# A change to a kernel

A Trainium2 kernel in raw Bass. Each change is traced through the code before it is run; then its result is given, and at the end why.

## The inputs

From the reference program:

~~~python
D_MODEL = 2048
BATCH = 1
SEQ = 256
DEPTH = 2
Q_BLOCK = 128
ROPE_THETA = 500000.0
ROPE_FRACTION_DENOM = 4
NORM_EPS = 1e-6
A_HEADS = 4
A_QK_DIM = 64
A_V_DIM = 128
B_HEADS = 4
B_HEAD_DIM = 128
IDX_HEADS = 8
IDX_DIM = 64
IDX_TOPK_MAX = 256
C_HEADS = 8
C_NOPE_DIM = 128
C_ROPE_DIM = 64
C_QK_DIM = C_NOPE_DIM + C_ROPE_DIM
C_V_DIM = 128
C_KV_RANK = 512
N_BRANCHES = 3
A_OUT = A_HEADS * A_V_DIM
B_OUT = B_HEADS * B_HEAD_DIM
C_OUT = C_HEADS * C_V_DIM
MIX_WIDTH = A_OUT + B_OUT + C_OUT
IN_WIDTHS = (
    A_HEADS * 2 * A_QK_DIM,
    A_HEADS * 2 * A_QK_DIM,
    A_OUT,
    B_HEADS * B_HEAD_DIM,
    B_HEAD_DIM,
    B_HEAD_DIM,
    IDX_HEADS * IDX_DIM,
    IDX_DIM,
    IDX_HEADS,
    C_HEADS * C_QK_DIM,
    C_KV_RANK,
    C_ROPE_DIM,
    N_BRANCHES * D_MODEL,
)
IN_WIDTH = sum(IN_WIDTHS)
D_FF = ((8 * D_MODEL + 3 * 256 - 1) // (3 * 256)) * 256
kernel_name = 'hybrid_gated_diff_dsa_mla_block'
_drawn_inputs = setup_inputs
def setup_inputs(seed: int = 0) -> dict:
    key = jax.random.key(seed)
    ks = jax.random.split(key, 20)
    def nrm(k, shape, scale):
        return jax.random.normal(k, shape, jnp.float32) * scale
    def gain(k, n):
        return 1.0 + 0.02 * jax.random.normal(k, (DEPTH, n), jnp.float32)
    return {
        'x': nrm(ks[0], (BATCH, SEQ, D_MODEL), 1.0),
        'attn_norm': gain(ks[1], D_MODEL),
        'w_in': nrm(ks[2], (DEPTH, D_MODEL, IN_WIDTH), D_MODEL ** -0.5),
        'a_q_norm': gain(ks[3], A_QK_DIM),
        'a_k_norm': gain(ks[4], A_QK_DIM),
        'a_lambda': nrm(ks[5], (DEPTH, 4, A_QK_DIM), 0.1),
        'a_sub_norm': gain(ks[6], A_V_DIM),
        'b_q_norm': gain(ks[7], B_HEAD_DIM),
        'b_k_norm': gain(ks[8], B_HEAD_DIM),
        'idx_k_norm': gain(ks[9], IDX_DIM),
        'c_q_norm': gain(ks[10], C_QK_DIM),
        'c_kv_norm': gain(ks[11], C_KV_RANK),
        'w_kv_b': nrm(ks[12], (DEPTH, C_KV_RANK, C_HEADS * (C_NOPE_DIM + C_V_DIM)), C_KV_RANK ** -0.5),
        'c_k_norm': gain(ks[13], C_QK_DIM),
        'w_branch': nrm(ks[14], (DEPTH, MIX_WIDTH, D_MODEL), MIX_WIDTH ** -0.5),
        'w_out': nrm(ks[15], (DEPTH, D_MODEL, D_MODEL), D_MODEL ** -0.5),
        'ffn_norm': gain(ks[16], D_MODEL),
        'w_gate_up': nrm(ks[17], (DEPTH, D_MODEL, 2 * D_FF), D_MODEL ** -0.5),
        'w_down': nrm(ks[18], (DEPTH, D_FF, D_MODEL), D_FF ** -0.5),
    }
def setup_inputs(seed=0):
    import zlib
    import numpy as np
    out = dict(_drawn_inputs(seed))
    spreads = {}
    factors = {'attn_norm': 3.419,
     'a_q_norm': 8.0,
     'a_k_norm': 8.0,
     'a_sub_norm': 7.711,
     'b_q_norm': 8.0,
     'b_k_norm': 8.0,
     'idx_k_norm': 6.831,
     'c_q_norm': 8.0,
     'c_kv_norm': 8.0,
     'c_k_norm': 8.0,
     'ffn_norm': 2.701}
    for name, (base, spread) in spreads.items():
        noise = np.random.default_rng([zlib.crc32(name.encode()), seed]).standard_normal(out[name].shape)
        drawn = base * np.exp(spread * noise) if base else spread * noise
        out[name] = __import__('jax').numpy.asarray(drawn.astype(out[name].dtype))
    for name, factor in factors.items():
        out[name] = (out[name] * factor).astype(out[name].dtype)
    return out
~~~

## The kernel

This version passes the check below. Parts that the changes do not touch are left out, as marked.

~~~python
import math
from contextlib import ExitStack, contextmanager
import numpy as np
import concourse.bass as bass
from concourse import mybir
from concourse.alu_op_type import AluOpType as ALU
F32 = mybir.dt.float32
F32R = mybir.dt.float32r
ACT = mybir.ActivationFunctionType
AX = mybir.AxisListType.X
ds = bass.ds
P = 128
SEQ, D, DEPTH = 256, 2048, 2
NT = SEQ // P
KT = D // P
A_HEADS, A_QK, A_V = 4, 64, 128
B_HEADS, B_DIM = 4, 128
I_HEADS, I_DIM = 8, 64
C_HEADS, C_NOPE, C_ROPE, C_V, C_RANK = 8, 128, 64, 128, 512
C_QK = C_NOPE + C_ROPE
# ... lines 21 to 26 left out
AQ, AK, AV, BQ, BK, BV, IQ, IK, IW, CQ, CKV, CKR, GATES = [sum(W_COLS[:n]) for n in range(len(W_COLS) + 1)]
N = 512
KU = 2
RING = 4
# ... lines 31 to 50 left out
KEYS = 3 * P
# ... lines 52 to 55 left out
ROPE_AT = {"a": 0, "b": 2 * ROT["a"], "c": 2 * (ROT["a"] + ROT["b"])}
# ... lines 57 to 59 left out
GA, _, _, _, GSUB, GBQ, GBK, GIK, GCQ, GCK, G_W = [sum(w for _, w in GAINS[:n]) for n in range(len(GAINS) + 1)]
def rope_table():
    pos = np.arange(SEQ, dtype=np.float32)
    out = []
    for rot in ROT.values():
        half = rot // 2
        inv = (np.float32(THETA) ** (-np.arange(half, dtype=np.float32) * np.float32(2.0) / np.float32(rot)))
# ... lines 67 to 69 left out
class Steps:
    def __init__(self, eng, sem, mark):
        self.eng, self.sem, self.mark, self.base, self.n = eng, sem, mark, 0, 0
    def hold(self):
        self.eng.sem_inc(self.mark, 1)
    def __call__(self, ins, wait=True):
        self.n += 1
        ins.then_inc(self.sem, 1)
        if wait:
            self.eng.wait_ge(self.sem, self.base + self.n)
    @contextmanager
    def turn(self, i, count, stride):
# ... lines 82 to 85 left out
        self.eng.sem_inc(self.sem, stride - self.n)
        self.base, self.n = base, n + count * stride
def hybrid_trunk(nc, x, attn_norm, w_in, a_q_norm, a_k_norm, a_lambda, a_sub_norm, b_q_norm, b_k_norm,
# ... lines 89 to 92 left out
    gate_store = nc.dram_tensor("gate_store", (DEPTH * NG, P, NT * N), F32, kind="Internal").ap()
    with ExitStack() as ctx:
        def sb(name, shape, dt=F32):
            return ctx.enter_context(nc.sbuf_tensor(name, shape, dt))
        def sem(name):
            return ctx.enter_context(nc.semaphore(name))
        acc = ctx.enter_context(nc.psum_tensor("acc", [P, 8, 512], F32))
        xs = sb("xs", [P, NT, D])
        opa = [sb("opa_hi", [P, KT, SEQ], F32R), sb("opa_lo", [P, KT, SEQ], F32R)]
        opb = [sb("opb_hi", [P, KT, SEQ], F32R), sb("opb_lo", [P, KT, SEQ], F32R)]
        raw = sb("w_raw", [P, RING, KU, N])
        w_hi = sb("w_hi", [P, RING, KU, N], F32R)
        w_lo = sb("w_lo", [P, RING, KU, N], F32R)
# ... lines 106 to 108 left out
        small = sb("small", [P, 4096])
# ... lines 110 to 112 left out
        ident = sb("ident", [P, P])
        causal = sb("causal", [P, KEYS])
        gcol = sb("gcol", [P, 72])
        gnow = sb("gnow", [P, 2 * KT + 4])
# ... lines 117 to 120 left out
        root_sb = sb("root_sb", [P, 48])
        lam = sb("lam", [P, 8])
        laminit = sb("laminit", [P, DEPTH, 2])
# ... lines 124 to 136 left out
        hid_t = arena[:, 0:4 * NF * SEQ].rearrange("p (k s) -> p k s", k=4 * NF)
        lamb = small[:, 3840:4096].rearrange("p (f d) -> p f d", f=4)
        def part(a, n):
            return small[:, a:a + n]
        qk_n, qk_r = part(0, 512), part(512, 512)
        iq_t, bq_t, ik_t = part(1024, SEQ), part(1280, SEQ), part(1536, SEQ)
        ik_rows = part(1792, NT * P).rearrange("p (t n) -> p t n", t=NT)
        rope_q = part(2048, 2 * NT * C_ROPE).rearrange("p (f t n) -> p f t n", f=2, t=NT)
        qr_all = proj[:, :, IQ:IQ + C_HEADS * C_ROPE]
        kr_all = proj[:, :, AK:AK + C_HEADS * C_ROPE]
        s_sb = part(2304, 2 * KEYS).rearrange("p (m n) -> p m n", m=2)
        e_sb = part(3072, 2 * KEYS).rearrange("p (m n) -> p m n", m=2)
        bk_t = sb("bk_t", [P, SEQ])
        p_t = sb("p_t", [P, 2, KEYS])
        t_row = part(0, NT * N).rearrange("p (t n) -> p t n", t=NT)
        sg = part(1024, NT * N).rearrange("p (t n) -> p t n", t=NT)
        gg = part(2048, NT * N).rearrange("p (t n) -> p t n", t=NT)
        raw_landed = [sem(f"raw_landed{s}") for s in range(RING)]
# ... lines 155 to 164 stand in the diff
        rx_ready, rs_ready = sem("rx_ready"), sem("rs_ready")
        gnow_ready = sem("gnow_ready")
        x_t, x_hi, x_lo = sem("x_t"), sem("x_hi"), sem("x_lo")
        m_rows, m_t, m_hi, m_lo = sem("m_rows"), sem("m_t"), sem("m_hi"), sem("m_lo")
        ckv_t, ckv_hi, ckv_lo = sem("ckv_t"), sem("ckv_hi"), sem("ckv_lo")
        ao_rows, ao_t, ao_hi, ao_lo = sem("ao_rows"), sem("ao_t"), sem("ao_hi"), sem("ao_lo")
        i_staged, i_t, i_sb, i_scored, i_relu, i_summed = (sem("i_staged"), sem("i_t"), sem("i_sb"),
                                                           sem("i_scored"), sem("i_relu"), sem("i_summed"))
        lam_dots, lam_exp = sem("lam_dots"), sem("lam_exp")
        head = {h: {n: sem(f"{h}_{n}") for n in ("staged", "qk_t", "qk_sb", "scored", "maxed", "exped", "p_ready",
                                                  "p_t", "p_sb", "o_done", "o_hi", "o_out")} for h in "abc"}
        gate_saved = sem("gate_saved")
        gate_back = [sem(f"gate_back{r}") for r in range(3)]
        gate_open = sem("gate_open")
        sig_ready, h_t, h_sb, jit_hi, jit_lo = (sem("sig_ready"), sem("h_t"), sem("h_sb"), sem("jit_hi"), sem("jit_lo"))
        r_cq = rs[:, 48:64].rearrange("p (t h) -> p t h", t=NT)
        r_ao = rs[:, 64:72].rearrange("p (t h) -> p t h", t=NT)
        r_kv = rs[:, 72:74]
        block = ctx.enter_context(nc.Block())
        def units(l, blk):
            return l * (BLOCKS * UB) + blk * UB
        def lo_count(n, m):
            return n + (m + 1 + RING)
        def bank(pair, t=None, n=N):
            return acc[:, 2 * pair:2 * pair + 2, 0:n] if t is None else acc[:, 2 * pair + t, 0:n]
        @block.sync
        def _(sp):
# ... lines 192 to 195 left out
            def unit(n, m, w, l, u, col, width=N):
                slot = m % RING
                sp.wait_ge(lo_ready, lo_count(n, m - RING))
# ... lines 199 to 201 left out
            def load_x(j):
                sp.dma_start(xs[:, :, j * N:(j + 1) * N], x_rows[:, :, j * N:(j + 1) * N]).then_inc(x_ready[j], 16)
            def load_gain(l, i):
                at, (name, width) = sum(w for _, w in GAINS[:i]), GAINS[i]
                sp.dma_start(gains[:, at:at + width],
                             gain_of[name][l:l + 1, :].to_broadcast([P, width])).then_inc(gains_landed, 16)
            def load_lambda(l):
                sp.dma_start(lamb, a_lambda.rearrange("l f d -> l (f d)")[l:l + 1, :].to_broadcast([P, 4 * A_QK])
                             .rearrange("p (f d) -> p f d", f=4)).then_inc(gains_landed, 16)
            x_rows = x.rearrange("a (t p) n -> p (a t) n", p=P)
            for l in range(DEPTH):
# ... lines 213 to 258 left out
            for j in range(NC):
                sp.wait_ge(x_ready[j], 16 * (DEPTH + 1))
                sp.dma_start(out_rows[:, :, j * N:(j + 1) * N], xs[:, :, j * N:(j + 1) * N]).then_inc(stored[j], 16)
# ... lines 262 to 264 left out
        def _(pool):
            pool.memset(ident[:, :], 0.0).then_inc(pool_const, 1)
            pool.memset(causal[:, :], 0.0).then_inc(pool_const, 1)
            pool.sem_inc(lo_ready, RING)
            pool.wait_ge(pool_const, 2)
            pool.affine_select(out=ident[:, :], in_=ident[:, :], compare_op=ALU.not_equal, fill=1.0, base=0,
# ... lines 271 to 276 left out
        def _(pe):
            def unit(n, m, op, kt, pair, first, last, width=N):
                s = m % RING
# ... lines 280 to 286 left out
                for k in range(KU):
                    for t in range(NT):
                        mm = pe.matmul(bank(pair, t, width), op[0][:, kt + k, t * P:(t + 1) * P], w_lo[:, s, k, 0:width],
                                       start=False, stop=(last and k == KU - 1))
                mm.then_inc(unit_done, 1)
# ... lines 292 to 298 left out
            def rows_to_cols(b0, rows, tiles=4):
                for k in range(tiles):
                    for t in range(NT):
                        at = k * SEQ + t * P
                        mm = pe.transpose(acc[:, b0 + at // 512, at % 512:at % 512 + P],
                                          rows[:, t, k * P:(k + 1) * P], ident[:, :])
                return mm
            def scores(out, q, k, done):
                for j in range(len(q)):
                    pe.matmul(out[:, 0:P], q[j][:, 0:P], k[j][:, 0:P], start=(j == 0), stop=(j == len(q) - 1))
                for j in range(len(q)):
                    mm = pe.matmul(out[:, P:KEYS], q[j][:, P:SEQ], k[j], start=(j == 0), stop=(j == len(q) - 1))
                if done is not None:
                    mm.then_inc(done, 1)
            def probs_t(b, e, done):
                for j in range(3):
                    mm = pe.transpose(acc[:, b, j * P:(j + 1) * P], e[:, j * P:(j + 1) * P], ident[:, :])
                mm.then_inc(done, 1)
# ... lines 317 to 339 stand in the diff
                with pe.Fori(1, PROJ1 // 2) as i:
                    n = pe.snap(units(l, 0) + i * (2 * UB))
                    g = pe.snap(l * ACT_GROUPS + i * 2)
                    for e in range(2):
                        pe.wait_ge(act_emptied, g + (e + 1))
                        whole(n, e * UB, opa, e, {}, N)
                for i in range(PROJ2 // 2):
                    n = units(l, PROJ1 + i * 2)
                    g = l * ACT_GROUPS + PROJ1 + i * 2
                    h = l * PROJ2 + i * 2
                    for e in range(2):
                        pe.wait_ge(act_emptied, g + (e + 1))
                        last = i * 2 + e == PROJ2 - 1
                        def ckv_cols():
                            pe.wait_ge(act_emptied, l * ACT_GROUPS + (2 + PROJ1 + 2))
                            pe.wait_ge(i_sb, h + e)
                            rows_to_cols(4, proj[:, :, CKV:CKV + C_RANK]).then_inc(ckv_t, 1)
                        def pair_t():
                            if last:
                                pe.wait_ge(ckv_lo, l + 1)
                            if h + e == l * PROJ2:
                                pe.wait_ge(i_staged, l + 1)
                                for t in range(NT):
                                    pe.transpose(acc[:, 4, SEQ + t * P:SEQ + (t + 1) * P], ik_rows[:, t], ident[:, :])
                                    pe.transpose(acc[:, 5, t * P:(t + 1) * P], proj[:, t, BK:BK + P], ident[:, :])
                            at = IQ + (i * 2 + e) * P
                            for t in range(NT):
                                mm = pe.transpose(acc[:, 4, t * P:(t + 1) * P], proj[:, t, at:at + P], ident[:, :])
                            mm.then_inc(i_t, 1)
# ... lines 369 to 374 left out
                        whole(n, e * UB, opa, e, {4: pair_t, 5: pair_scores} | ({1: ckv_cols} if last else {}),
                              N if i or e else STUB)
                A = head["a"]
                for i in range(A_HEADS // 2):
# ... lines 379 to 381 left out
                    for e in range(2):
                        pe.wait_ge(act_emptied, g + (e + 1))
                        def a_t():
                            pe.wait_ge(A["staged"], l + 1)
                            for m, at in enumerate((AQ, AK)):
                                for t in range(NT):
                                    mm = pe.transpose(acc[:, 4, m * SEQ + t * P:m * SEQ + (t + 1) * P],
                                                      proj[:, t, at + (i * 2 + e) * P:at + (i * 2 + e + 1) * P],
                                                      ident[:, :])
                            mm.then_inc(A["qk_t"], 1)
                        def a_scores():
                            pe.wait_ge(A["qk_sb"], h + (e + 1))
                            for m in range(2):
                                r = slice(64 * m, 64 * m + 64)
                                scores(acc[:, 5 + m, 0:KEYS], [qk_n[r, 0:SEQ]], [qk_n[r, SEQ:2 * SEQ]],
# ... lines 397 to 400 left out
                        def a_out():
# ... lines 402 to 404 left out
                            at = AV + (i * 2 + e) * A_V
                            v_rows = proj[:, :, at:at + A_V]
                            pe.matmul(acc[:, 7, 0:P], pt[:, 0:P], v_rows[:, 0], start=True, stop=True)
                            pe.matmul(acc[:, 7, P:SEQ], pt[:, P:SEQ], v_rows[:, 0], start=True, stop=False)
                            pe.matmul(acc[:, 7, P:SEQ], pt[:, SEQ:KEYS], v_rows[:, 1], start=False,
                                      stop=True).then_inc(A["o_done"], 1)
                        whole(n, e * UB, opa, e, {1: a_t, 2: a_scores, 5: a_p_t, 6: a_out})
# ... lines 412 to 419 left out
                for i in range(C_HEADS // 2):
# ... lines 421 to 424 left out
                    for e in range(2):
                        pe.wait_ge(act_emptied, g + (e + 1))
                        hc = i * 2 + e
                        def c_t():
                            pe.wait_ge(C["staged"], h + (e + 1))
                            for t in range(NT):
                                cq = CQ + hc * C_QK + C_ROPE
                                if e == 0:
                                    pe.transpose(acc[:, 5, t * P:(t + 1) * P], qr_all[:, t, i * P:(i + 1) * P], ident[:, :])
                                    pe.transpose(acc[:, 5, SEQ + t * P:SEQ + (t + 1) * P],
                                                 kr_all[:, t, i * P:(i + 1) * P], ident[:, :])
                                pe.transpose(acc[:, 4, t * P:(t + 1) * P], proj[:, t, cq:cq + C_NOPE], ident[:, :])
                                mm = pe.transpose(acc[:, 4, SEQ + t * P:SEQ + (t + 1) * P], kv[:, t, hc, 0:C_NOPE],
                                                  ident[:, :])
                            mm.then_inc(C["qk_t"], 1)
# ... lines 440 to 451 left out
                        def b_t():
                            at = BQ + i * B_DIM
                            for t in range(NT):
                                mm = pe.transpose(acc[:, 5, t * P:(t + 1) * P], proj[:, t, at:at + B_DIM], ident[:, :])
                            mm.then_inc(B["qk_t"], 1)
# ... lines 457 to 498 left out
                def x_cols(j):
                    pe.wait_ge(dve_emptied, l * DVE_GROUPS + (CREDIT + V_OUT + j + 1))
                    pe.wait_ge(x_lo, l * (2 * NC) + (NC + j))
                    rows_to_cols(4, xs[:, :, j * N:(j + 1) * N]).then_inc(x_t, 1)
                for j in range(NC):
# ... lines 504 to 517 left out
                    whole(units(l, B_OUT + j), 0, opa, j % 2, {1: last_merged} if j == 0 else {1: next_x}, N, need_m)
# ... lines 519 to 522 left out
                def need_ff(m):
                    if m == 0:
                        pe.wait_ge(x_lo, l * (2 * NC) + (2 * NC - 1))
                    if m == 6:
                        pe.wait_ge(x_lo, l * (2 * NC) + 2 * NC)
# ... lines 528 to 539 left out
                def down(n, m0, kk, value, first, last, after={}):
                    pe.wait_ge(jit_lo, value)
                    for c in range(NC):
# ... lines 543 to 546 left out
                        for u in range(2):
                            unit(n, m0 + 2 * c + u, opa, JIT + 4 * (kk % 2) + KU * u, c, first and u == 0, last and u == 1)
# ... lines 549 to 555 left out
                next_x = {4: lambda: first_x_cols(l + 1, 0), 5: lambda: first_x_cols(l + 1, 1),
                          7: lambda: first_x_cols(l + 1, 2)}
                for e in range(2):
                    down(units(l, BLOCKS - 2 + e), 0, 1 + e, l * NF + (NF - 1 + e), False, e == 1,
                         next_x if e == 1 and l + 1 < DEPTH else {})
        @block.scalar
        def _(act):
            def copy(out, in_, scale=1.0):
                return act.activation(out, in_, ACT.Copy, scale=scale)
            def hi(n, nq, m):
                s = m % RING
                act.wait_ge(raw_landed[s], nq + 16 * (m // RING + 1))
                act.wait_ge(unit_done, n + (m + 1))
                copy(w_hi[:, s], raw[:, s]).then_inc(hi_ready, 1)
            def through(n, nq, m0, after, units_=UB):
                for m in range(UB):
                    if m < units_:
                        hi(n, nq, m0 + m + RING)
# ... lines 574 to 576 left out
                n, q = units(l, blk), l * (BLOCKS * UB * 4) + blk * UB * 4
                if i is None:
                    return n, q
                return act.snap(n + i * (per * UB)), act.snap(q + i * (per * UB * 4))
            def done(n, m):
                act.wait_ge(unit_done, n + (RING + m + 1))
            def root(value, v, r):
                act.wait_ge(var_ready, value)
                act.activation(r, v, ACT.Sqrt).then_inc(root_ready, 1)
            def split_hi(value, t_sem, dst, b0, gain, h_sem):
                act.wait_ge(t_sem, value)
                src = acc[:, b0:b0 + 2, :].rearrange("p b (k s) -> p (b k) s", s=SEQ)
                if gain is None:
                    copy(dst, src).then_inc(h_sem, 1)
                    return
                for k in range(4):
                    ins = copy(dst[:, k], src[:, k], gain[:, k:k + 1])
                ins.then_inc(h_sem, 1)
# ... lines 595 to 615 stand in the diff
                if l == 0:
                    first_x_hi(2)
                    hi(n, nq, 3)
                    first_x_hi(3)
                else:
                    hi(n, nq, 3)
                    first_x_hi(2)
                def leave_proj(n, m, pair, col, width=N):
                    done(n, m)
                    act.wait_ge(rx_ready, l * 2 + 1)
                    for t in range(NT):
                        ins = copy(proj[:, t, ds(col, width)], bank(pair, t, width), rx[:, t:t + 1])
                    ins.then_inc(act_emptied, 1)
                through(n, nq, 0, {1: lambda n: first_x_hi(3)} if l else {})
                through(n, nq, UB, {0: lambda n: root(l * ROOTS + 1, stats[:, 0:2], root_sb[:, 0:2]),
                                    2: lambda n: leave_proj(n, 7, 0, 0),
                                    7: lambda n: leave_proj(n, UB + 7, 1, N)})
                with act.Fori(1, PROJ1 // 2) as i:
# ... lines 634 to 636 left out
                root(l * ROOTS + 2, stats[:, 0:44], root_sb[:, 0:44])
                for i in range(PROJ2 // 2):
                    n, nq = bases(l, PROJ1 + i * 2)
                    h = l * PROJ2 + i * 2
                    for e in range(2):
                        def pair_sb(n):
                            act.wait_ge(i_t, h + (e + 1))
                            if h + e == l * PROJ2:
                                copy(ik_t, acc[:, 4, SEQ:2 * SEQ])
                                copy(bk_t[:, :], acc[:, 5, 0:SEQ])
                            copy(iq_t, acc[:, 4, 0:SEQ]).then_inc(i_sb, 1)
# ... lines 648 to 653 left out
                        def ckv_split(n):
                            split_hi(l + 1, ckv_t, opb[0][:, 0:4], 4, gnow[:, 2 * KT:2 * KT + 4], ckv_hi)
# ... lines 656 to 659 left out
                def save_gate(n, m, e, value, chunk, saved):
                    done(n, m)
                    act.wait_ge(gate_saved, saved)
                    for t in range(NT):
                        ins = copy(nat[:, t], bank(e, t), rx[:, t:t + 1])
                    ins.then_inc(act_emptied, 1)
                    act.wait_ge(act_emptied, value)
                    act.dma_start(gate_store[ds(chunk, 1)].rearrange("a p n -> p (a n)"),
                                  nat.rearrange("p t n -> p (t n)")).then_inc(gate_saved, 16)
                def exps(S, value, maps):
                    act.wait_ge(S["maxed"], value)
                    for m in maps:
                        for t, (a, b) in enumerate(SEG):
                            ins = act.activation(e_sb[:, m, a:b], s_sb[:, m, a:b], ACT.Exp, bias=nmax[:, m, t:t + 1],
                                                 accum_out=sums[:, m, t:t + 1])
                    ins.then_inc(S["exped"], 1)
                A, B, C = head["a"], head["b"], head["c"]
                for i in range(A_HEADS // 2):
                    n, nq = bases(l, B_A + i * 2)
                    h = l * A_HEADS + i * 2
                    for e in range(2):
                        def a_qk_sb(n):
                            act.wait_ge(A["qk_t"], h + (e + 1))
                            copy(qk_n, acc[:, 4, :]).then_inc(A["qk_sb"], 1)
                        def a_p_sb(n):
                            act.wait_ge(A["p_t"], h + (e + 1))
                            copy(p_t[:, 0], acc[:, 4, 0:KEYS]).then_inc(A["p_sb"], 1)
                        def a_o(n):
                            act.wait_ge(A["o_done"], h + (e + 1))
                            copy(proj[:, :, ds(AQ + i * (2 * A_V) + e * A_V, A_V)],
                                 acc[:, 7, 0:SEQ].rearrange("p (t n) -> p t n", t=NT)).then_inc(A["o_out"], 1)
# ... lines 691 to 699 left out
                def leave_kv(m):
                    j = m // 2
                    done(n, m)
                    copy(kv_rows[:, :, j * N:(j + 1) * N], bank(j % 2)).then_inc(act_emptied, 1)
                through(n, nq, 0, {m: (lambda n, m=m: leave_kv(m)) for m in (1, 3, 5, 7)} |
                        {6: lambda n: root(l * ROOTS + 3, stats[:, 0:34], root_sb[:, 0:34])})
                for i in range(C_HEADS // 2):
# ... lines 707 to 709 left out
                    for e in range(2):
                        def c_qk_sb(n):
                            act.wait_ge(C["qk_t"], h + (e + 1))
                            if e == 0:
                                copy(qk_r, acc[:, 5, :])
                            copy(qk_n, acc[:, 4, :]).then_inc(C["qk_sb"], 1)
                        def c_exps(n):
                            exps(C, h + (e + 1), (0,))
                        def b_sb(n):
                            if e == 0:
                                act.wait_ge(B["qk_t"], hb + 1)
                                copy(bq_t[:, :], acc[:, 5, 0:SEQ]).then_inc(B["qk_sb"], 1)
                            else:
                                act.wait_ge(B["p_t"], hb + 1)
                                copy(p_t[:, 1], acc[:, 5, 0:KEYS]).then_inc(B["p_sb"], 1)
                        def c_p_sb(n):
# ... lines 726 to 729 left out
                            copy(p_t[:, 0, SEQ:KEYS], acc[:, 4, SEQ:KEYS], r_kv[:, 1:2]).then_inc(C["p_sb"], 1)
                        def b_exps(n):
                            exps(B, hb + 1, (1,))
                        def b_o(n):
                            act.wait_ge(B["o_done"], hb + 1)
                            copy(opb[0][:, ds(i + A_HEADS, 1), :].rearrange("p a s -> p (a s)"),
                                 acc[:, 5, 0:SEQ]).then_inc(B["o_hi"], 1)
                        def c_o(n):
                            act.wait_ge(C["o_done"], h + (e + 1))
                            copy(opb[0][:, ds(i * 2 + (A_HEADS + B_HEADS + e), 1), :].rearrange("p a s -> p (a s)"),
                                 acc[:, 7, 0:SEQ]).then_inc(C["o_hi"], 1)
# ... lines 741 to 810 left out
                def sigmoids(n, m, value):
                    done(n, m)
                    act.wait_ge(dve_emptied, value)
                    for t in range(NT):
                        ins = act.activation(sg[:, t], bank(0, t), ACT.Sigmoid, scale=rx[:, 2 + t:3 + t])
                    ins.then_inc(sig_ready, 1)
# ... lines 817 to 833 left out
                def jit(value, kk, slot):
                    act.wait_ge(h_sb, value)
                    copy(opa[0][:, JIT + 4 * slot:JIT + 4 * slot + 4], hid_t[:, ds(kk * 4, 4)]).then_inc(jit_hi, 1)
# ... lines 837 to 852 left out
        def _(dve):
            step = Steps(dve, dve_step, dve_mark)
            def wait(s, v):
                dve.wait_ge(s, v)
            def tt(out, a, b, op):
                return dve.tensor_tensor(out, a, b, op)
            def bc(ap, n):
                return ap.unsqueeze(3).to_broadcast([P, ap.shape[1], ap.shape[2], n])
            def over(ap, h):
                return ap.unsqueeze(2).to_broadcast([P, ap.shape[1], h, ap.shape[2]])
            def gain(at, d, h):
                return gains[:, at:at + d].unsqueeze(1).unsqueeze(1).to_broadcast([P, NT, h, d])
            def heads(ap, h):
                return ap.rearrange("p t (h d) -> p t h d", h=h)
            def squares(src, dst):
                h, d = src.shape[2], src.shape[3]
                v = tmp[:, 0:NT * h * d].rearrange("p (t h d) -> p t h d", t=NT, h=h)
                step(tt(v, src, src, ALU.mult))
                step(dve.tensor_reduce(dst, v, AX, ALU.add))
            def rope(X, h, rot, at):
                half = rot // 2
                ta = tmp[:, 0:NT * h * rot].rearrange("p (t h d) -> p t h d", t=NT, h=h)
                tb = tmp[:, 512:512 + NT * h * rot].rearrange("p (t h d) -> p t h d", t=NT, h=h)
                cc, ss = rope_sb[:, :, at:at + rot], rope_sb[:, :, at + rot:at + 2 * rot]
                step(tt(ta, X[:, :, :, 0:rot], over(cc, h), ALU.mult), False)
                step(tt(tb[:, :, :, 0:half], X[:, :, :, half:rot], over(ss[:, :, 0:half], h), ALU.mult), False)
                step(tt(tb[:, :, :, half:rot], X[:, :, :, 0:half], over(ss[:, :, half:rot], h), ALU.mult))
# ... lines 880 to 882 left out
            def reciprocal_roots(value, a, b, out, ready):
                v, r, y, z = stats[:, a:b], root_sb[:, a:b], tmp[:, 0:b - a], tmp[:, 64:64 + b - a]
                wait(root_ready, value)
# ... lines 886 to 889 left out
                tt(out, y, z, ALU.mult).then_inc(ready, 1)
            def chunk_squares(j):
                v = tmp[:, 0:NT * N].rearrange("p (t n) -> p t n", t=NT)
                c = xs[:, :, j * N:(j + 1) * N]
                step(tt(v, c, c, ALU.mult))
                step(dve.tensor_reduce(xsq[:, :, j], v, AX, ALU.add))
            def row_factors(l, which, value):
                step(dve.tensor_reduce(stats[:, 0:NT], xsq[:, :, :], AX, ALU.add))
                mean(0, NT, D).then_inc(var_ready, 1)
                wait(var_ready, value)
                reciprocal_roots(value, 0, NT, rx[:, 2 * which:2 * which + 2], rx_ready)
                wait(rx_ready, l * 2 + which + 1)
            def split_lo(value, h_sem, hi_, lo_, b0, gain_, l_sem):
                wait(h_sem, value)
                src = acc[:, b0:b0 + 2, :].rearrange("p b (k s) -> p (b k) s", s=SEQ)
                if gain_ is None:
                    tt(lo_, src, hi_.bitcast(F32), ALU.subtract).then_inc(l_sem, 1)
                    return
                for k in range(4):
                    ins = dve.scalar_tensor_tensor(lo_[:, k], src[:, k], gain_[:, k:k + 1], hi_[:, k].bitcast(F32),
                                                   ALU.mult, ALU.subtract)
                ins.then_inc(l_sem, 1)
            def softmax_in(S, value, b0, maps, scale, mask):
                m0, m1 = maps[0], maps[-1] + 1
                k = m1 - m0
                wait(S["scored"], value)
                step(dve.scalar_tensor_tensor(s_sb[:, m0:m1], acc[:, b0:b0 + k, 0:KEYS], scale,
                                              mask.unsqueeze(1).to_broadcast([P, k, KEYS]), ALU.mult, ALU.add))
                for t, (a, b) in enumerate(SEG):
                    ins = dve.tensor_reduce(nmax[:, m0:m1, t], s_sb[:, m0:m1, a:b], AX, ALU.max, negate=True)
                    if t == 0:
                        step(ins, False)
                ins.then_inc(S["maxed"], 1)
            def softmax_out(S, value, m):
                wait(S["exped"], value)
                step(dve.reciprocal(rsum[:, m], sums[:, m]))
                for t, (a, b) in enumerate(SEG):
                    ins = dve.tensor_scalar(e_sb[:, m, a:b], e_sb[:, m, a:b], rsum[:, m, t:t + 1], None, ALU.mult)
                    if t == 0:
                        step(ins, False)
                ins.then_inc(S["p_ready"], 1)
            def lo(n, m):
                s = m % RING
                wait(hi_ready, n + (m + 1))
                tt(w_lo[:, s], raw[:, s], w_hi[:, s].bitcast(F32), ALU.subtract).then_inc(lo_ready, 1)
            def through(n, m0, after, units_=UB, before={}):
                for m in range(UB):
                    for f in before.get(m, ()):
                        f()
                    if m < units_:
                        lo(n, m0 + m + RING)
                    for f in after.get(m, ()):
                        f()
            for l_ in range(DEPTH):
                init = 0.8 - 0.6 * math.exp(-0.3 * l_)
                step(dve.memset(laminit[:, l_, 0:1], init), False)
                step(dve.memset(laminit[:, l_, 1:2], 1.0 - init))
            dve.sem_inc(dve_emptied, CREDIT)
            dve.sem_inc(gains_free, 1)
            dve.sem_inc(i_summed, 1)
            dve.sem_inc(head["a"]["o_out"], 1)
            dve.sem_inc(head["b"]["o_out"], 1)
# ... lines 952 to 958 stand in the diff
                wait(unit_done, units(l, BLOCKS - 1) + (RING + 2 * j + 2))
                c = slice(j * N, (j + 1) * N)
                tt(xs[:, :, c], xs[:, :, c], bank(j), ALU.add).then_inc(dve_emptied, 1)
                wait(dve_emptied, l * DVE_GROUPS + (CREDIT + V_DN + j + 1))
# ... lines 963 to 980 stand in the diff
                    first_x_lo(2)
                else:
                    first_x_lo(2)
                    lo(units(l, 0), 3)
                    first_x_lo(3)
                def lambdas():
                    wait(gains_landed, (l + 1) * (16 * (len(GAINS) + 1)))
                    wait(rope_landed, 16)
                    dots = tmp[:, 0:2 * A_QK].rearrange("p (f d) -> p f d", f=2)
                    step(tt(dots, lamb[:, 0::2], lamb[:, 1::2], ALU.mult))
                    dve.tensor_reduce(lam[:, 0:2], dots, AX, ALU.add).then_inc(lam_dots, 1)
                    step(dve.tensor_scalar(gains[:, GSUB:GSUB + A_V], gains[:, GSUB:GSUB + A_V],
                                           laminit[:, l, 1:2], None, ALU.mult))
                def latent_tables():
                    half, at = C_ROPE // 2, ROPE_AT["c"]
                    cc, ss = rope_sb[:, :, at:at + C_ROPE], rope_sb[:, :, at + C_ROPE:at + 2 * C_ROPE]
                    def g(a, n):
                        return gains[:, GCQ + a:GCQ + a + n].unsqueeze(1).to_broadcast([P, NT, n])
                    step(tt(rope_q[:, 0], cc, g(0, C_ROPE), ALU.mult), False)
                    step(tt(rope_q[:, 1, :, 0:half], ss[:, :, 0:half], g(half, half), ALU.mult), False)
                    step(tt(rope_q[:, 1, :, half:], ss[:, :, half:], g(0, half), ALU.mult), False)
                    nope = slice(GCK + C_ROPE, GCK + C_QK)
                    step(tt(gains[:, nope], gains[:, nope], gains[:, GCQ + C_ROPE:GCQ + C_QK], ALU.mult))
                def projected(block):
                    wait(act_emptied, l * ACT_GROUPS + (2 + block + 1))
                s_a = stats[:, 0:32].rearrange("p (t h) -> p t h", t=NT)
                def projected_squares(col, src, h, dst):
                    projected(col // N)
                    squares(heads(src, h), dst)
                through(units(l, 0), 0, {2 * j + 1: [lambda j=j: chunk_squares(j)] for j in range(NC)}, UB,
                        {2: [lambda: first_x_lo(3)]} if l else {})
# ... lines 1012 to 1024 left out
                wait(var_ready, l * ROOTS + 2)
                reciprocal_roots(l * ROOTS + 2, 0, 44, rs[:, 0:44], rs_ready)
                wait(rs_ready, l * 3 + 1)
# ... lines 1028 to 1031 left out
                def normed(X, h, d, r, g, rot, at):
                    step(tt(X, X, bc(r, d), ALU.mult))
                    step(tt(X, X, g, ALU.mult))
                    rope(X, h, rot, at)
# ... lines 1036 to 1055 left out
                for i in range(PROJ2):
                    n = units(l, PROJ1 + i)
                    def norm_a():
                        a4 = heads(proj[:, :, ds(AQ + i * (4 * A_QK), 4 * A_QK)], 4)
                        g4 = gains[:, ds(GA + i * A_QK, A_QK)].unsqueeze(1).unsqueeze(1).to_broadcast([P, NT, 4, A_QK])
                        normed(a4, 4, A_QK, r_a[:, :, ds(i * 4, 4)], g4, ROT["a"], ROPE_AT["a"])
                    def norm_b():
                        b1 = heads(proj[:, :, ds(BQ + i * B_DIM, B_DIM)], 1)
                        normed(b1, 1, B_DIM, r_bq[:, :, ds(i, 1)], gain(GBQ, B_DIM, 1), ROT["b"], ROPE_AT["b"])
                    def pair_sums():
                        wait(i_relu, l * PROJ2 + i + 1)
                        for m in range(2):
                            for t, (a, b) in enumerate(SEG):
                                ins = dve.scalar_tensor_tensor(score_i[:, a:b], s_sb[:, m, a:b],
                                                               iws[:, t, ds(i * 2 + m, 1)], score_i[:, a:b],
                                                               ALU.mult, ALU.add)
                                if (m, t) != (1, 1):
                                    step(ins, (m, t) == (0, 1))
                        ins.then_inc(i_summed, 1)
                        wait(i_summed, l * PROJ2 + i + 2)
                    def ckv_split():
                        split_lo(l + 1, ckv_hi, opb[0][:, 0:4], opb[1][:, 0:4], 4, gnow[:, 2 * KT:2 * KT + 4], ckv_lo)
                    before, after = {7: [pair_sums]}, {2: [norm_a], 3: [norm_b]}
                    if i == 0:
                        after[0] = [index_rows, norm_bk, lambda: dve.sem_inc(i_staged, 1), index_weights]
# ... lines 1081 to 1083 left out
                    if i == PROJ2 - 1:
                        before[2] = [ckv_split]
                        after[3].append(lambda: dve.sem_inc(A["staged"], 1))
                    through(n, 0, after, UB, before)
                step(tt(score_i[:, :], score_i[:, :], causal[:, :], ALU.add))
                wait(lam_exp, l + 1)
# ... lines 1090 to 1096 left out
                def ao_squares(i):
                    wait(A["o_out"], l * A_HEADS + i + 2)
# ... lines 1099 to 1102 left out
                for i in range(A_HEADS):
                    h = l * A_HEADS + i
                    n = units(l, B_A + i)
                    def cq_squares():
                        at = CQ + i * (2 * C_QK)
                        squares(heads(proj[:, :, at:at + 2 * C_QK], 2), s_cq[:, :, i * 2:i * 2 + 2])
                    def q_rope():
                        half, at = C_ROPE // 2, CQ + i * (2 * C_QK)
# ... lines 1111 to 1120 left out
                    def a_probs():
                        wait(A["exped"], h + 1)
# ... lines 1123 to 1126 left out
                        for t, (a, b) in enumerate(SEG):
                            ins = dve.scalar_tensor_tensor(e_sb[:, 0, a:b], e_sb[:, 0, a:b], rsum[:, 0, t:t + 1],
# ... lines 1129 to 1131 left out
                        ins.then_inc(A["p_ready"], 1)
# ... lines 1133 to 1152 left out
                def k_squares(j):
                    wait(act_emptied, l * ACT_GROUPS + (2 + G_KV + j + 1))
                    squares(kv[:, :, 2 * j:2 * j + 2, 0:C_NOPE], s_ck[j // 2][:, :, j % 2 * 2:j % 2 * 2 + 2])
                def k_means(b):
# ... lines 1157 to 1160 left out
                    wait(var_ready, l * ROOTS + 3 + b)
                def k_roots(b):
                    a, z = ((0, 34), (34, 42))[b]
                    reciprocal_roots(l * ROOTS + 3 + b, a, z, rs[:, 48 + a:48 + z], rs_ready)
                    wait(rs_ready, l * 3 + 2 + b)
# ... lines 1166 to 1170 left out
                def stage_k(hc):
                    for t in range(NT):
                        k = kv[:, t, hc, 0:C_NOPE]
                        ins = dve.scalar_tensor_tensor(k, k, rck[:, t, hc:hc + 1], gains[:, GCK + C_ROPE:GCK + C_QK],
# ... lines 1175 to 1177 left out
                    ins.then_inc(C["staged"], 1)
# ... lines 1179 to 1181 left out
                for hc in range(C_HEADS):
                    i, e = hc // 2, hc % 2
                    h, hb = l * C_HEADS + hc, l * B_HEADS + i
                    def c_in():
                        wait(C["scored"], h + 1)
# ... lines 1187 to 1189 left out
                        for t, (a, b) in enumerate(SEG):
                            ins = dve.tensor_reduce(nmax[:, 0, t:t + 1], s_sb[:, 0, a:b], AX, ALU.max, negate=True)
                            if t == 0:
                                step(ins, False)
                        ins.then_inc(C["maxed"], 1)
                    def out_lo(S, value, b, kt):
                        wait(S["o_hi"], value)
# ... lines 1197 to 1219 left out
                    if hc == C_HEADS - 1:
                        after[7] = [lambda: dve.sem_inc(gains_free, 1), lambda: dve.sem_inc(ao_rows, 1), lambda: c_lo(hc)]
                    through(units(l, B_C + hc), 0, after, UB, before)
                m_ = nat[:, :, :]
                def merge_part(j, n, e0, r, piece):
                    pair, last = ((0, 1), (3, 5), (1, 7))[r]
                    wait(unit_done, n + (RING + last + 1))
                    wait(gate_open, l * (NC * 3) + j * 3 + (r + 1))
                    gate = gates[:, ds(piece, 1)].rearrange("p k (t n) -> p (k t) n", t=NT)
                    tt(t_row if r else m_, bank(pair), gate, ALU.mult).then_inc(dve_emptied, 1)
                    wait(dve_emptied, e0 + (CREDIT + r + 1))
# ... lines 1231 to 1247 left out
                def x_chunk(j):
                    wait(unit_done, units(l, B_OUT + j) + (RING + UB))
                    c = slice(j * N, (j + 1) * N)
                    tt(xs[:, :, c], xs[:, :, c], bank(j % 2), ALU.add).then_inc(dve_emptied, 1)
                    wait(dve_emptied, l * DVE_GROUPS + (CREDIT + V_OUT + j + 1))
# ... lines 1253 to 1260 left out
                def gate_part(j):
                    wait(sig_ready, l * NF + j + 1)
                    for t in range(NT):
                        ins = dve.scalar_tensor_tensor(gg[:, t], bank(0, t), rx[:, 2 + t:3 + t], sg[:, t],
# ... lines 1265 to 1267 left out
                    ins.then_inc(dve_emptied, 1)
                    wait(dve_emptied, l * DVE_GROUPS + j * 2 + (CREDIT + V_FF + 1))
                def up_part(j, n):
                    wait(unit_done, n + (RING + 2 * UB))
                    wait(h_sb, l * NF + j + 1)
                    for t in range(NT):
                        ins = dve.scalar_tensor_tensor(nat[:, t], bank(1, t), rx[:, 2 + t:3 + t], gg[:, t],
# ... lines 1275 to 1277 left out
                    ins.then_inc(dve_emptied, 1)
                def jit(value, kk, slot):
                    wait(jit_hi, value)
                    s = slice(JIT + 4 * slot, JIT + 4 * slot + 4)
                    tt(opa[1][:, s], hid_t[:, ds(kk * 4, 4)], opa[0][:, s].bitcast(F32), ALU.subtract).then_inc(jit_lo, 1)
# ... lines 1283 to 1294 left out
                through(units(l, B_DN), 0, {
                    3: [lambda: dve.tensor_copy(gnow[:, 0:KT], gcol[:, ds(l * KT + KT, KT)]).then_inc(gnow_ready, 1)]})
# ... lines 1297 to 1308 left out
def kernel(**inputs):
# ... lines 1310 to 1320 left out
    shape = (1, SEQ, D)
# ... lines 1322 to 1325 left out
~~~

## The check

Each version is built for the chip and then run in the instruction-level simulator with its race detector on. The run must end, and the outputs must be finite and agree with the reference within bounds. A version can fail by a data race, a semaphore race, a deadlock, NaN or inf, wrong values, a read of memory that it has not written, or a refusal by the build. The simulator fills memory that was never written with NaN and refuses most reads of bytes that still belong to an earlier tile.

## Change 1, to the kernel above

~~~diff
--- before.py
+++ after.py
@@ -155,10 +155,11 @@
         hi_ready, unit_done = sem("hi_ready"), sem("unit_done")
         lo_ready = sem("lo_ready")
         act_emptied, dve_emptied = sem("act_emptied"), sem("dve_emptied")
-        const_landed, gains_landed = sem("const_landed"), sem("gains_landed")
+        attn_landed, const_landed, gains_landed = sem("attn_landed"), sem("const_landed"), sem("gains_landed")
         stored = [sem(f"stored{j}") for j in range(NC)]
         x_ready = [sem(f"x_ready{j}") for j in range(NC)]
         rope_landed = sem("rope_landed")
+        half_t, half_hi, half_lo, gcol_out = sem("half_t"), sem("half_hi"), sem("half_lo"), sem("gcol_out")
         pool_const, gcol_t, gains_free = sem("pool_const"), sem("gcol_t"), sem("gains_free")
         dve_step, dve_mark = sem("dve_step"), sem("dve_mark")
         var_ready, root_ready = sem("var_ready"), sem("root_ready")
@@ -317,23 +318,43 @@
             def out_t(b, v, pt, done):
                 pe.matmul(acc[:, b, 0:SEQ], v[:, 0], pt[:, 0:SEQ], start=True, stop=False)
                 pe.matmul(acc[:, b, P:SEQ], v[:, 1], pt[:, SEQ:KEYS], start=False, stop=True).then_inc(done, 1)
+            pe.sem_inc(unit_done, RING)
             pe.wait_ge(pool_const, 5)
-            pe.wait_ge(const_landed, 16 * 3)
-            pe.transpose(acc[:, 7, 0:72], small[0:72, 0:P], ident[0:72, 0:72]).then_inc(gcol_t, 1)
-            pe.sem_inc(unit_done, RING)
+            pe.wait_ge(attn_landed, 16)
+            pe.transpose(acc[:, 7, 0:DEPTH * KT], small[0:DEPTH * KT, 0:P],
+                         ident[0:DEPTH * KT, 0:DEPTH * KT]).then_inc(gcol_t, 1)
+            def other_norms():
+                pe.wait_ge(const_landed, 16 * 2)
+                pe.wait_ge(gnow_ready, 1)
+                pe.transpose(acc[:, 7, 0:72], small[0:72, 0:P], ident[0:72, 0:72]).then_inc(gcol_t, 1)
+            def first_half(half):
+                for k in (0, 1) if half == 0 else (2, 3):
+                    for t in range(NT):
+                        at = k * SEQ + t * P
+                        mm = pe.transpose(acc[:, 4 + at // 512, at % 512:at % 512 + P], xs[:, t, k * P:(k + 1) * P], ident[:, :])
+                mm.then_inc(half_t if half == 0 else x_t, 1)
             def first_x_cols(l, j):
                 pe.wait_ge(x_ready[j], l * 16 + 16)
                 rows_to_cols(2 * j, xs[:, :, j * N:(j + 1) * N]).then_inc(x_t, 1)
             for l in range(DEPTH):
                 def need_x(m):
-                    if m % 2 == 0:
+                    if l == 0 and m == 0:
+                        pe.wait_ge(half_lo, 1)
+                    elif l == 0 and m == 1:
+                        pe.wait_ge(x_lo, 1)
+                    elif m % 2 == 0:
                         pe.wait_ge(x_lo, l * (2 * NC) + (m // 2 + 1))
+                def second_x():
+                    first_x_cols(0, 1)
+                    other_norms()
+                def last_x():
+                    pe.wait_ge(gcol_out, 1)
+                    first_x_cols(0, 3)
                 if l == 0:
-                    first_x_cols(0, 0)
-                    first_x_cols(0, 1)
-                    pe.wait_ge(gnow_ready, 1)
-                rest = {0: lambda: first_x_cols(0, 2), 2: lambda: first_x_cols(0, 3)} if l == 0 else \
-                    {1: lambda: first_x_cols(l, 3)}
+                    pe.wait_ge(x_ready[0], 16)
+                    first_half(0)
+                    first_half(1)
+                rest = {0: second_x, 1: lambda: first_x_cols(0, 2), 3: last_x} if l == 0 else {1: lambda: first_x_cols(l, 3)}
                 for e in range(2):
                     pe.wait_ge(act_emptied, l * ACT_GROUPS + (e + 1))
                     whole(units(l, 0), e * UB, opa, e, rest if e == 0 else {}, N, need_x if e == 0 else None)
@@ -595,21 +616,32 @@
             row = 0
             for g in (attn_norm, ffn_norm, c_kv_norm):
                 rows = g.rearrange("l (k p) -> (l k) p", p=P)
-                act.dma_start(small[row:row + rows.shape[0], 0:P], rows).then_inc(const_landed, 16)
+                act.dma_start(small[row:row + rows.shape[0], 0:P], rows).then_inc(const_landed if row else attn_landed, 16)
                 row += rows.shape[0]
             act.dma_start(rope_sb[:, :, :], rope_tab.rearrange("(t p) n -> p t n", p=P)).then_inc(rope_landed, 16)
             act.sem_inc(act_emptied, 2)
             act.wait_ge(pool_const, 5)
             act.sem_inc(m_lo, 1)
             act.sem_inc(h_sb, 1)
+            copy(root_sb[:, 47:48], ident[:, 0:1])
             for l in range(DEPTH):
                 n, nq = bases(l, 0)
                 def first_x_hi(j):
                     split_hi(l * (2 * NC) + (j + 1), x_t, opa[0][:, 4 * j:4 * j + 4], 2 * j,
                              gnow[:, 4 * j:4 * j + 4], x_hi)
-                hi(n, nq, 0)
                 act.wait_ge(gnow_ready, l + 1)
-                first_x_hi(0)
+                if l == 0:
+                    src = acc[:, 4:6, :].rearrange("p b (k s) -> p (b k) s", s=SEQ)
+                    act.wait_ge(half_t, 1)
+                    copy(opa[0][:, 0], src[:, 0], gnow[:, 0:1])
+                    copy(opa[0][:, 1], src[:, 1], gnow[:, 1:2]).then_inc(half_hi, 1)
+                    hi(n, nq, 0)
+                    act.wait_ge(x_t, 1)
+                    copy(opa[0][:, 2], src[:, 2], gnow[:, 2:3])
+                    copy(opa[0][:, 3], src[:, 3], gnow[:, 3:4]).then_inc(x_hi, 1)
+                else:
+                    hi(n, nq, 0)
+                    first_x_hi(0)
                 hi(n, nq, 1)
                 first_x_hi(1)
                 hi(n, nq, 2)
@@ -952,7 +984,7 @@
             dve.sem_inc(head["c"]["o_out"], 1)
             dve.sem_inc(gate_saved, 16)
             wait(gcol_t, 1)
-            step(dve.tensor_copy(gcol[:, :], acc[:, 7, 0:72]))
+            step(dve.tensor_copy(gcol[:, 0:DEPTH * KT], acc[:, 7, 0:DEPTH * KT]))
             dve.tensor_copy(gnow[:, 0:KT], gcol[:, 0:KT]).then_inc(gnow_ready, 1)
             wait(pool_const, 5)
             def x_done(l, j):
@@ -963,18 +995,34 @@
                 dve.sem_inc(x_ready[j], 16)
             for l in range(DEPTH):
                 A, B, C = head["a"], head["b"], head["c"]
-                step(dve.tensor_copy(gnow[:, KT:2 * KT], gcol[:, ds(l * KT + DEPTH * KT, KT)]), False)
-                step(dve.tensor_copy(gnow[:, 2 * KT:], gcol[:, ds(l * 4 + 2 * DEPTH * KT, 4)]))
+                def other_gains():
+                    if l == 0:
+                        wait(gcol_t, 2)
+                        step(dve.tensor_copy(gcol[:, DEPTH * KT:], acc[:, 7, DEPTH * KT:72]))
+                        dve.sem_inc(gcol_out, 1)
+                    step(dve.tensor_copy(gnow[:, KT:2 * KT], gcol[:, (DEPTH + l) * KT:(DEPTH + l + 1) * KT]), False)
+                    step(dve.tensor_copy(gnow[:, 2 * KT:], gcol[:, 2 * DEPTH * KT + l * 4:2 * DEPTH * KT + l * 4 + 4]))
                 def first_x_lo(j):
                     split_lo(l * (2 * NC) + (j + 1), x_hi, opa[0][:, 4 * j:4 * j + 4], opa[1][:, 4 * j:4 * j + 4],
                              2 * j, gnow[:, 4 * j:4 * j + 4], x_lo)
-                lo(units(l, 0), 0)
-                first_x_lo(0)
-                if l:
+                if l == 0:
+                    src = acc[:, 4:6, :].rearrange("p b (k s) -> p (b k) s", s=SEQ)
+                    for half, ready, done in ((0, half_hi, half_lo), (2, x_hi, x_lo)):
+                        wait(ready, 1)
+                        for k in (half, half + 1):
+                            ins = dve.scalar_tensor_tensor(opa[1][:, k], src[:, k], gnow[:, k:k + 1],
+                                                           opa[0][:, k].bitcast(F32), ALU.mult, ALU.subtract)
+                        ins.then_inc(done, 1)
+                        if half == 0:
+                            lo(0, 0)
+                else:
+                    lo(units(l, 0), 0)
+                    first_x_lo(0)
                     x_done(l - 1, 2)
                 lo(units(l, 0), 1)
                 first_x_lo(1)
                 lo(units(l, 0), 2)
+                other_gains()
                 if l:
                     x_done(l - 1, 3)
                     lo(units(l, 0), 3)
~~~

### Trace

1. Hunks in order.
- Semaphores `attn_landed`, `half_t`, `half_hi`, `half_lo`, `gcol_out` are new.
- PE: `unit_done` gets RING before the constant transpose. That transpose shrinks to 32 rows (bank 7, columns 0:32). The 72-row one moves to `other_norms`. Chunk 0 is transposed by halves into banks 4 and 5. `need_x` and `rest` change for l = 0.
- ACT: the first gain DMA signals `attn_landed`. A copy into `root_sb[:, 47:48]` is added. `gnow_ready` is awaited before `hi(0)`, and chunk 0 is split in halves.
- DVE: the first `gcol` copy takes 32 columns. `other_gains` moves after `lo(2)`. The low parts of chunk 0 go by halves.

2. DMA counts. The gains have 32, 32 and 8 rows. Row 0 signals `attn_landed` 16, and rows 32:64 and 64:72 bring `const_landed` to 32. PE waits `attn_landed, 16` before reading `small[0:32]`, and `const_landed, 16 * 2` before reading `small[0:72]`, with `attn_landed` already passed. Each full count covers its DMAs, so no row is read before it lands. The DMA into rows 32:72 may overlap the first transpose, on other partitions.

3. Does the later read of `small[0:72, 0:P]` meet a new writer? `lamb` is columns 3840:4096. `rope_q`, `ik_rows` and the other tables start at 512 or above. `qk_n` and `t_row` use column 0, but are written after projection work. DVE passes `wait(gcol_t, 2)` before all of that, and later ACT writes follow PE work issued behind this transpose. Closed for the printed writers.

4. Bank 7. The first transpose gives `gcol_t` 1. DVE copies 0:32 with a waited step, then signals `gnow_ready`. `other_norms` waits for `gnow_ready` 1 before rewriting bank 7, so the read is over. The second transpose gives `gcol_t` 2. DVE copies 32:72, the step waits, and `dve.sem_inc(gcol_out, 1)` follows. `last_x` waits for `gcol_out` before chunk 3 goes to banks 6 and 7. Since the increment stands behind a completion wait, its being a sequencer operation does no harm.

5. Chunk 0 placement. Half 0: k = 0, 1 gives `at` = 0, 128, 256, 384, all bank 4. Half 1: k = 2, 3 gives 512 to 896, bank 5. The view `p b (k s) -> p (b k) s` of `acc[:, 4:6]` with s = 256 puts indices 0, 1 in bank 4 and 2, 3 in bank 5. Values and gains agree: index k uses `gnow[:, k:k+1]`.

6. Can two engines meet in a bank here? PE writes bank 5 while ACT reads bank 4 after `half_t`. DVE reads bank 4 after `half_hi`, while ACT may read bank 5 after `x_t` 1. DVE reads bank 5 only after `x_hi` 1. The PSUM page of the Trainium skill makes different banks safe. The increment sits on the second ACT copy of each half, and ACT's queue is strict FIFO, as in `split_hi`.

7. Reuse of banks 4 and 5 by chunk 2. `first_x_cols(0, 2)` runs in `rest[1]`. `need_x(1)` waits `x_lo, 1`, which comes after DVE's last read of bank 5, itself after ACT's `x_hi`. Bank 4's readers are earlier in the same chains. The body of `whole` (lines 292 to 298) is left out. Its argument is called `after` elsewhere, so callback 1 follows unit 1 and its need. The alternative order would expose bank 5, but nothing printed shows it.

8. The other banks. Unit 0 accumulates in banks 0 and 1, which no transpose now uses in layer 0. Chunk 1 goes to banks 2 and 3 after unit 0. The e = 1 pass enters them only after unit 6 of e = 0 has passed `x_lo` 4, so both readers are done.

9. Operand readiness by unit. Unit 0 uses k 0, 1: `half_lo` 1. Unit 1 uses k 2, 3: `x_lo` 1. Unit 2 needs `x_lo` 2 (chunk 1), unit 4 needs 3, unit 6 needs 4. Units 3, 5 and 7 use chunks already waited for. The high parts precede the low ones in each chain.

10. Is there a cycle at the start? PE issues both halves without waiting on ACT. ACT does half 0, `hi(0)` and half 1; DVE does half 0, `lo(0)` and half 1. Unit 0 runs, then `second_x` gives `x_t` 2 and `gcol_t` 2. ACT `hi(1)`, `first_x_hi(1)`, `hi(2)`; DVE `lo(1)`, `first_x_lo(1)`, `lo(2)`. Unit 1 needs `lo(1)`, then chunk 2 gives `x_t` 3. DVE's `other_gains` needs only `gcol_t` 2, issued after unit 0. `first_x_lo(2)` follows `x_hi` 3, then `lo(3)` frees unit 3. `last_x` needs `gcol_out`, already given, and makes `x_t` 4 for `first_x_hi(3)` and `first_x_lo(3)`. No cycle. `hi(0..3)` need `unit_done` at most 4, which the moved `sem_inc` supplies.

11. Layer 1. ACT now waits `gnow_ready, 2` before `hi(0)`. DVE gives it in layer 0's `B_DN` block after m = 3, which needs only layer 0 work. ACT's remaining layer 0 splits are issued before this wait, so nothing circular arises. PE's `rest` keeps `{1: first_x_cols(l, 3)}`.

12. `gnow` ordering. DVE reads `gnow[:, 0:KT]` after `half_hi`, which ACT gives after `gnow_ready`; the same-engine write is thus complete. Does the moved write of `gnow[:, KT:]` overtake an old reader? Layer 0's FFN and latent splits ended before layer 1's `x_hi` values. New readers come behind `ckv_t`, which PE issues long after consuming `lo(3)`, issued after the waited step. The slices at l = 1, 48:64 and 68:72, match the row layout.

13. The added ACT copy. `ident` is read after `pool_const` 5. Column 47 of `root_sb` lies outside the printed root ranges, at most 44, so it reads written bytes and disturbs nothing shown. It is fp32 in SBUF, legal for ScalarE. `copy` is defined above it.

14. Steps and counts. `other_gains` lies outside any `turn`, so `step` just counts higher, and its last operation waits for the total. Five more semaphores stay below the 256 on the core, of which some are reserved, by the printed names. No SBUF is added.

15. Weighing. The riskiest new access is chunk 2's transpose into banks 4 and 5, closed by `pe.wait_ge(x_lo, 1)` in `need_x(1)`. The residual doubts are the unseen callback order in `whole` and the unseen early writers of `small`. A pass is the forecast.

Verdict before the run: it passes the check (chance of passing: 86 in 100).

### Result

The version passed the check. It also gave the right result on a Trainium2 chip.

## Why change 1 passed

A near version failed with a data race:

~~~text
PsumBankConflict: PSUM bank conflict (core 0): PE WRITE(acc) and the earlier Activation READ(acc) both use PSUM bank 1, partitions 0-31, and nothing orders them: the earlier instruction is Activation instruction #10 and engine PE is only synchronized with Activation instructions through #8.
Prior Instruction I-11714 : ACT Activation out=[dt.float32r@opa_hi_set+768:[[4096, 128], [1, 256]]] in=[dt.float32@acc_set+768:[[4096, 128], [1, 256]], 0, dt.float32@gnow_set+3:[[36, 128], [1, 1]], 0] func=ActivationFunctionType.Copy  update:S[x_hi]++1
[cut]
~~~

From that version to this one:

~~~diff
--- before.py
+++ after.py
@@ -332,5 +332,5 @@
                     for t in range(NT):
                         at = k * SEQ + t * P
-                        mm = pe.transpose(acc[:, at // 512, at % 512:at % 512 + P], xs[:, t, k * P:(k + 1) * P], ident[:, :])
+                        mm = pe.transpose(acc[:, 4 + at // 512, at % 512:at % 512 + P], xs[:, t, k * P:(k + 1) * P], ident[:, :])
                 mm.then_inc(half_t if half == 0 else x_t, 1)
             def first_x_cols(l, j):
@@ -632,5 +632,5 @@
                 act.wait_ge(gnow_ready, l + 1)
                 if l == 0:
-                    src = acc[:, 0:2, :].rearrange("p b (k s) -> p (b k) s", s=SEQ)
+                    src = acc[:, 4:6, :].rearrange("p b (k s) -> p (b k) s", s=SEQ)
                     act.wait_ge(half_t, 1)
                     copy(opa[0][:, 0], src[:, 0], gnow[:, 0:1])
@@ -1007,5 +1007,5 @@
                              2 * j, gnow[:, 4 * j:4 * j + 4], x_lo)
                 if l == 0:
-                    src = acc[:, 0:2, :].rearrange("p b (k s) -> p (b k) s", s=SEQ)
+                    src = acc[:, 4:6, :].rearrange("p b (k s) -> p (b k) s", s=SEQ)
                     for half, ready, done in ((0, half_hi, half_lo), (2, x_hi, x_lo)):
                         wait(ready, 1)
~~~

The near version put chunk 0's transposes in banks 0 and 1, where unit 0 accumulates. Unit 0 waits in `need_x` only for `pe.wait_ge(half_lo, 1)`, which covers k = 0 and 1. The message names an ACT read at `acc_set+768` with `gnow_set+3`. 768 is 512 + 256, so it is bank 1, k = 3, the copy that raises `x_hi`. PE was synchronized only through #8. Counting back from #10 through k = 2 gives `hi(0)`, the high weights of unit 0. The PE write is likely unit 0's matmul for t = 1, in bank 1; the message does not name that instruction.

Writing chunk 0's transposes to banks 4 and 5, and reading them through `acc[:, 4:6, :]`, removes the overlap: unit 0 writes banks 0 and 1 while ACT and DVE still read bank 5. The rule is the PSUM page's, and the message's: two engines on one bank and quadrant must be ordered, whatever the columns.

The easiest place left to break is the reuse of banks 4 and 5 by `first_x_cols(0, 2)`. `pe.wait_ge(x_lo, 1)` before unit 1 closes it. That increment follows DVE's last read of bank 5, which itself waited for ACT's `x_hi`. Bank 7 is kept by `gnow_ready` 1 and then `gcol_out`.

The trace in hindsight. The forecast was right. Steps 6 to 8 decided it: separate banks for the halves, unit 0 alone in banks 0 and 1, and `x_lo` 1 before chunk 2 returns to banks 4 and 5. Step 7 rested on a guess about the left-out body of `whole`, that callback 1 runs after unit 1's wait. Step 3 covered only the printed writers of `small`, and step 13 only the printed ranges of `root_sb`. The simulator's pass settles these doubts for its race and value checks, and the chip gave the right result. The trace did not discuss the old placement in banks 0 and 1, though step 8 states that unit 0 uses them.

To carry over. When a wait on a whole operand is split so that the first matmul starts after half of it, check that the matmul's output banks are not those where the other half is still being read. Then find the wait that guards the next reuse of the staging banks.
